# A change to a kernel

A Trainium2 kernel in raw Bass. Each change is traced through the code before it is run; then its result is given, and at the end why.

## The inputs

From the reference program:

~~~python
D_MODEL = 1024
BATCH = 1
SEQ = 512
DEPTH = 1
RET_HEADS = 4
RET_DK = 256
RET_DV = 512
RET_QK = RET_HEADS * RET_DK
RET_V = RET_HEADS * RET_DV
RET_CHUNK = 128
ROPE_BASE = 10000.0
LRU_WIDTH = 1536
LRU_BLOCKS = 8
LRU_BLOCK = LRU_WIDTH // LRU_BLOCKS
CONV_WIDTH = 4
LRU_C = 8.0
N_GROUPS = 4
EXPERTS_PER_GROUP = 8
N_EXPERTS = N_GROUPS * EXPERTS_PER_GROUP
TOP_K = 2
D_EXPERT = 512
MOE_ROWS = 128
IN_WIDTHS = (RET_QK, RET_QK, RET_V, RET_V, LRU_WIDTH, LRU_WIDTH, 2 * D_MODEL)
LN_EPS = 1e-5
DEEPNORM_ALPHA = (2.0 * DEPTH) ** 0.25
DEEPNORM_BETA = (8.0 * DEPTH) ** -0.25
kernel_name = 'hybrid_retention_rglru_hmoe_deepnorm'
~~~

The reference program's inputs, by name, type and shape:

~~~text
x: float32 [1, 512, 1024]
w_in: float32 [1, 1024, 11264]
b_merge: float32 [1, 2048]
conv_w: float32 [1, 4, 1536]
conv_b: float32 [1, 1536]
w_rg_r: float32 [1, 8, 192, 192]
b_rg_r: float32 [1, 1536]
w_rg_i: float32 [1, 8, 192, 192]
b_rg_i: float32 [1, 1536]
lru_lambda: float32 [1, 1536]
w_ret_o: float32 [1, 2048, 1024]
w_lru_o: float32 [1, 1536, 1024]
w_out: float32 [1, 1024, 1024]
ln1_g: float32 [1, 1024]
ln1_b: float32 [1, 1024]
w_group: float32 [1, 1024, 4]
b_group: float32 [1, 4]
w_exp_router: float32 [1, 1024, 32]
b_exp_router: float32 [1, 32]
w_e_gate: float32 [1, 32, 1024, 512]
w_e_up: float32 [1, 32, 1024, 512]
w_e_down: float32 [1, 32, 512, 1024]
ln2_g: float32 [1, 1024]
ln2_b: float32 [1, 1024]
~~~

## The kernel

This version passes the check below. Parts that the changes do not touch are left out, as marked.

~~~python
from contextlib import ExitStack
import numpy as np
import concourse.bass as bass
from concourse import mybir
F32 = mybir.dt.float32
F32R = mybir.dt.float32r
BF16 = mybir.dt.bfloat16
I32, U32 = mybir.dt.int32, mybir.dt.uint32
ALU = mybir.AluOpType
ACT = mybir.ActivationFunctionType
AX = mybir.AxisListType.X
ds = bass.ds
P = 128
TOKENS, D = 512, 1024
TT = TOKENS // P
KD = D // P
HEADS, DK, DV = 4, 256, 512
WIDTH, BLOCK = 1536, 192
WT = WIDTH // P
GROUPS, PER_GROUP, EXPERTS, FE = 4, 8, 32, 512
OFF_Q, OFF_K, OFF_V = 0, HEADS * DK, 2 * HEADS * DK
OFF_G = OFF_V + HEADS * DV
OFF_U = OFF_G + HEADS * DV
OFF_GATE = OFF_U + WIDTH
# ... lines 25 to 27 left out
ROWS = 64
# ... lines 29 to 33 left out
NEAR = 4
# ... lines 35 to 38 left out
V_CONV_W, V_CONV_B, V_BR, V_BI, V_LAM, V_MERGE, V_ROWS = 0, 48, 60, 72, 84, 96, 112
RING = 4
U_LRU = 0
U_GREC = U_LRU + 24
# ... lines 43 to 57 left out
class Unit:
    def __init__(self, base, j=0, i=0, per=0, ring=RING):
        assert per % ring == 0
        self.at = (base, i, per, ring)
        self.n = base + j + per * i
        self.j = j
        self.slot = (base + j) % ring
        self.fill = (base + j) // ring + (per // ring) * i + 1
    def ahead(self, d):
        base, i, per, ring = self.at
        return Unit(base, self.j + d, i, per, ring)
# ... lines 69 to 81 left out
def layer(nc, io, out):
    ctx = ExitStack()
    with ctx:
# ... lines 85 to 90 left out
        bank = ctx.enter_context(nc.psum_tensor("bank", [P, 8, 512], F32))
        xt_hi, xt_lo = at("xt_hi", 0, [P, KD, TOKENS], F32R), at("xt_lo", 16, [P, KD, TOKENS], F32R)
        raw = at("raw", 32, [P, RING, 1024])
        w_hi, w_lo = at("w_hi", 48, [P, RING, 1024], F32R), at("w_lo", 64, [P, RING, 1024], F32R)
        merge = at("merge", 80, [P, KD, TOKENS])
        x_rows = at("x_rows", 144, [P, TT, D])
        vec_rows = at("vec_rows", 160, [P, P])
# ... lines 98 to 146 left out
        def small(name, cols, dt=F32, size=4):
            t = at(name, c[0], [P, cols], dt)
            c[0] += (cols * size + 31) // 32 * 32 / 1024
            return t
        ident = small("ident", P)
        vec = small("vec", V_ROWS)
# ... lines 153 to 194 left out
        hi_done, split_done, units_done = sem("hi_done"), sem("split_done"), sem("units_done")
        vec_in, x_in, vec_turned, vec_ready = sem("vec_in"), [sem(f"x_in{t}") for t in range(TT)], sem("vec_turned"), sem("vec_ready")
        ident_ok, xt_turned, xt_hi_ok, xt_split = sem("ident_ok"), sem("xt_turned"), sem("xt_hi_ok"), sem("xt_split")
# ... lines 198 to 200 left out
        gelu_ok, gates_ok, tanh_ok, decay_ok, sqrt_ok, tail_ok, conv_read, lru_split = sem("gelu_ok"), sem("gates_ok"), sem("tanh_ok"), sem("decay_ok"), sem("sqrt_ok"), sem("tail_ok"), sem("conv_read"), sem("lru_split")
# ... lines 202 to 221 left out
        m_done = sem("m_done")
        xg_in, xe_turned, xe_ok = sem("xg_in"), sem("xe_turned"), sem("xe_ok")
        m_silu, h_ok, h_turned, ht_ok = sem("m_silu"), sem("h_ok"), sem("h_turned"), sem("ht_ok")
        pick_ok, yhi_ok, ylo_ok, z_made, z_added = sem("pick_ok"), sem("yhi_ok"), sem("ylo_ok"), sem("z_made"), sem("z_added")
        ovf_in, cur_w_ok, marks = sem("ovf_in"), sem("cur_w_ok"), sem("marks")
        pe_marks, x_idx_set = sem("pe_marks"), sem("x_idx_set")
        ln2_in = sem("ln2_in")
        f_mean, f_squares, f_std, f_ok, stored = (sem(n) for n in ("f_mean", "f_squares", "f_std", "f_ok", "stored"))
        eps_set, z_redone = sem("eps_set"), sem("z_redone")
        x2_hi_ok, x2_split = sem("x2_hi_ok"), sem("x2_split")
        w_in = io["w_in"][0].rearrange("(k p) n -> p k n", p=P)
        w_lru = io["w_lru_o"][0].rearrange("(k p) n -> p k n", p=P)
        w_ret = io["w_ret_o"][0].rearrange("(k p) n -> p k n", p=P)
        w_out = io["w_out"][0].rearrange("(k p) n -> k p n", p=P)
        w_gate = io["w_e_gate"][0].rearrange("e (a p b) n -> p e a (b n)", p=P, b=NEAR)
        w_up = io["w_e_up"][0].rearrange("e (a p b) n -> p e a (b n)", p=P, b=NEAR)
        w_down = io["w_e_down"][0].rearrange("e (h p b) n -> p e h (b n)", p=P, b=2)
        x_view = io["x"][0].rearrange("(t p) d -> t p d", p=P)
        out_view = out[0].rearrange("(t p) d -> t p d", p=P)
        def row(v):
            return v.rearrange("a n -> (a n)").partition_broadcast(P)
        block = ctx.enter_context(nc.Block())
        @block.sync
        def _(sp):
            def load(u, dst_cols, src, k):
                sp.wait_ge(split_done, u.n + 1)
                dst = raw[:, u.slot, 0:dst_cols].rearrange("p (k n) -> p k n", k=k)
# ... lines 249 to 257 stand in the diff
                for g, w in enumerate((io["w_rg_r"][0], io["w_rg_i"][0])):
                    a = w[ds(2 * s, 1)].rearrange("a i o -> (a i) o")
                    b = w[ds(2 * s + 1, 1)].rearrange("a i o -> (a i) o")
                    for rows, part, block in ((slice(0, P), 0, a[0:128]), (slice(0, 64), 2, a[128:192])):
                        for dst, src in [(0, slice(0, BLOCK))] if g == 0 else [(BLOCK, slice(P, BLOCK)), (BLOCK + 64, slice(0, P))]:
                            sp.dma_start(rg_raw[rows, part, dst:dst + src.stop - src.start], block[:, src]).then_inc(rg_in, 16)
                    for rows, part, block in ((slice(64, P), 2, b[0:64]), (slice(0, P), 1, b[64:192])):
                        for dst, src in [(BLOCK, slice(0, BLOCK))] if g == 0 else [(0, slice(64, BLOCK)), (P, slice(0, 64))]:
                            sp.dma_start(rg_raw[rows, part, dst:dst + src.stop - src.start], block[:, src]).then_inc(rg_in, 16)
            with sp.Fori(0, 2) as i:
                for half in range(2):
                    s = 2 * i + half
                    for j in range(3):
                        if half == 0 and j == 0:
                            with sp.If(i > 0):
                                load_cols(Unit(U_LRU, 0, i, 12), s * 384 + OFF_U)
                        else:
                            load_cols(Unit(U_LRU, 6 * half + j, i, 12), s * 384 + (OFF_U + P * j))
                    for j in range(3):
                        if j == 2:
                            load_gates(s)
                        load_cols(Unit(U_LRU, 6 * half + 3 + j, i, 12), s * 384 + (OFF_GATE + P * j))
            for k in range(KD):
                load_cols(Unit(U_GREC, k), OFF_MERGE + D + P * k)
            with sp.Fori(0, 4) as i:
                for cc in range(2):
                    for part_k in range(2):
                        load(Unit(U_LO, 2 * cc + part_k, i, 4), 768, w_lru[:, 6 * part_k:6 * part_k + 6, ds(i * 256 + cc * P, P)], 6)
            def load_qk(h, u):
                for j in range(4):
                    load_cols(u.ahead(j), h * DK + (OFF_Q + P * j if j < 2 else OFF_K + P * (j - 2)))
            def load_vg(h, u):
# ... lines 290 to 292 left out
                for j in range(4):
                    load_cols(u.ahead(4 + j), h * DV + (OFF_G + P * j))
# ... lines 295 to 304 left out
            for a in range(KD // NEAR):
                ks, rows_a = slice(NEAR * a, NEAR * a + NEAR), slice(P * NEAR * a, P * NEAR * (a + 1))
                sp.dma_start(w_rt_v[:, ks, 0:GROUPS], io["w_group"][0][rows_a].rearrange("(p b) n -> p b n", b=NEAR)).then_inc(router_in, 16)
                sp.dma_start(w_rt_v[:, ks, GROUPS:36], io["w_exp_router"][0][rows_a].rearrange("(p b) n -> p b n", b=NEAR)).then_inc(router_in, 16)
# ... lines 309 to 316 left out
            for k in range(KD):
                load_cols(Unit(U_GRET, k), OFF_MERGE + P * k)
            load_ret(HEADS - 1, Unit(U_RET3))
            for k in range(KD):
                u = Unit(U_OUT, k)
                sp.wait_ge(split_done, u.n + 1)
                sp.dma_start(raw[:, u.slot, :], w_out[k]).then_inc(loaded[u.slot], 16)
            def load_x2(t):
                sp.wait_ge(units_done, U_RET3 + t + 1 + RING)
# ... lines 326 to 374 left out
                with sp.Fori(0, MAX_OVERFLOW) as j:
                    with sp.If(n_over > j):
                        e = sp.value_load(ovf_row[0:1, ds(j + 16, 1)], min_val=0, max_val=EXPERTS - 1)
                        sp.wait_ge(m_done, 6 * j + M_END)
                        for half in range(2):
                            for x, w in enumerate((w_gate, w_up)):
                                sp.dma_start(m_raw[2 * half + x][:, :].rearrange("p (k n) -> p k n", k=1),
                                             expert(w, e, half, half + 1)).then_inc(ovf_in, 16)
                        for half in range(2):
                            sp.dma_start(m_raw[4 + half][:, :].rearrange("p (k n) -> p k n", k=1),
                                         expert(w_down, e, half, half + 1)).then_inc(ovf_in, 16)
            for t in range(TT):
                if t < TT - 1:
                    sp.wait_ge(f_ok, 2 * t + 2)
                    sp.dma_start(out_view[t], x2[:, t, :]).then_inc(stored, 16)
                else:
                    for half in range(2):
                        sp.wait_ge(f_ok, 2 * t + half + 1)
                        cols = slice(512 * half, 512 * half + 512)
                        sp.dma_start(out_view[t][:, cols], x2[:, t, cols]).then_inc(stored, 16)
            sp.wait_ge(stored, 16 * (TT + 1))
        @block.gpsimd
        def _(pool):
            steps = Steps(pool, pool_steps)
            pool.memset(ident[:, :], 0.0).then_inc(ident_ok, 1)
            pool.wait_ge(ident_ok, 1)
            pool.affine_select(out=ident[:, :], in_=ident[:, :], compare_op=ALU.not_equal, fill=1.0, base=0,
# ... lines 402 to 408 stand in the diff
            for k in range(KD):
                pool.wait_ge(gret_ok, k + 1)
                steps(pool.tensor_tensor(acc[:, k, :], acc[:, k, :], g_ret[:, k, :], ALU.mult))
                steps.wait()
                pool.tensor_tensor(acc[:, k, :], acc[:, k, :], merge[:, k, :], ALU.add).then_inc(acc_ok, 1)
            pool.wait_ge(proj_ok, 2 * TT)
            pool.iota(iota_g[:, :], pattern=[[1, 4]], base=-4, channel_multiplier=0, allow_small_or_imprecise_dtypes=True)
            pool.iota(iota_e[:, :], pattern=[[1, 8]], base=-8, channel_multiplier=0, allow_small_or_imprecise_dtypes=True)
            pool.iota(part[:, :], pattern=[[1, 1]], base=0, channel_multiplier=1, allow_small_or_imprecise_dtypes=True)
            pool.iota(over_c[:, :], pattern=[[1, OVER]], base=EXPERTS, channel_multiplier=0, allow_small_or_imprecise_dtypes=True)
            pool.iota(iota_r[:, :], pattern=[[1, ROWS]], base=0, channel_multiplier=0, allow_small_or_imprecise_dtypes=True)
            pool.iota(val_f[:, :], pattern=[[0, 2], [P, TT]], base=-NO_ROW, channel_multiplier=1, allow_small_or_imprecise_dtypes=True)
            pool.iota(val[:, :], pattern=[[0, 2], [P, TT]], base=0, channel_multiplier=1)
            pool.iota(iota_t[:, :], pattern=[[1, TOKENS]], base=0, channel_multiplier=0, allow_small_or_imprecise_dtypes=True)
            pool.memset(ones_bf[:, :], 1.0).then_inc(pads_ok, 1)
            pool.wait_ge(pads_ok, 1)
            pool.affine_select(out=tri_bf[:, :], in_=ones_bf[:, :], compare_op=ALU.is_gt, fill=0.0, base=0,
                               pattern=[[1, P]], channel_multiplier=-1).then_inc(consts_ok, 1)
            last_x = pool.to_reg(TOKENS - 1)
            def gather_rows(idx):
                pool.indirect_dma_start(xg[0:ROWS, :], None, x2_dram, bass.IndirectOffsetOnAxis(ap=idx, axis=0),
                                        bounds_check=last_x, oob_is_err=False).then_inc(xg_in, 16)
            pool.wait_ge(x2_stored, 16 * TT)
            pool.wait_ge(first_idx, 1)
            pool.wait_ge(xe_turned, 1)
            pool.memset(xg[0:ROWS, :], 0.0).then_inc(xg_clear, 1)
            pool.wait_ge(xg_clear, 1)
# ... lines 436 to 448 left out
                pool.wait_ge(z_made, 4 * LAST)
                with pool.Fori(0, MAX_OVERFLOW) as j:
                    with pool.If(n_over > j):
                        col = pool.value_load(ovf_row[0:1, ds(j, 1)], min_val=0, max_val=LIST_COLS - 1)
                        pool.wait_ge(xe_turned, j + EXPERTS)
                        pool.wait_ge(xg_in, 16 * j + 16 * (EXPERTS - 1))
                        pool.tensor_copy(x_idx[0:ROWS, :], lists[0:ROWS, ds(col, 1)]).then_inc(x_idx_set, 1)
                        pool.wait_ge(x_idx_set, j + 1)
                        pool.sem_inc(idx_ok, 1)
                        gather_rows(x_idx[0:ROWS, :])
        @block.scalar
        def _(act):
            def copy(dst, src):
                return act.activation(dst, src, ACT.Copy)
            def split_hi(u):
                act.wait_ge(loaded[u.slot], 16 * u.fill)
                act.wait_ge(units_done, u.n + 1)
                copy(w_hi[:, u.slot, :], raw[:, u.slot, :]).then_inc(hi_done, 1)
            def done(u):
                act.wait_ge(units_done, u.n + 1 + RING)
            act.sem_inc(tanh_ok, 3)
            act.sem_inc(sqrt_ok, 3)
            act.sem_inc(decay_ok, 3)
            vectors = [("conv_w", V_CONV_W, 48), ("conv_b", V_CONV_B, 12), ("b_rg_r", V_BR, 12),
                       ("b_rg_i", V_BI, 12), ("lru_lambda", V_LAM, 12), ("b_merge", V_MERGE, 16)]
            for name, r, n in vectors:
                src = io[name][0]
# ... lines 476 to 484 stand in the diff
            act.activation(cur[:, 12:24], cur[:, 0:12], ACT.Exp, scale=-1.0).then_inc(lam_e, 1)
            def tail_gates(s, b):
                def gate(dst, g, j, x, where, first):
                    act.wait_ge(rg_done, 6 * s + where + 6)
                    bias = cur_v[dst:dst + x.shape[0], b, 5 + g, j:j + 1]
                    ins = act.activation((r_t, i_t)[g][dst:dst + x.shape[0], j, :], x, ACT.Sigmoid, bias=bias)
                    if not first:
                        ins.then_inc(gates_ok, 1)
                act.wait_ge(tail_ok, 3 * s + 4)
                for g, x in ((0, bank[:, 0, :]), (1, bank[:, 6, :])):
                    gate(0, g, 0, x, 2 * g + 2, False)
                act.wait_ge(tail_ok, 3 * s + 5)
                gate(0, 0, 1, bank[0:64, 1, :], 6, True)
                gate(64, 0, 1, bank[64:128, 7, :], 6, False)
                gate(0, 1, 1, bank[64:128, 1, :], 6, True)
                gate(64, 1, 1, bank[0:64, 7, :], 6, False)
                act.wait_ge(tail_ok, 3 * s + 6)
                for g, x in ((0, bank[:, 2, :]), (1, bank[:, 3, :])):
                    gate(0, g, 2, x, 2 * g + 2, False)
            def tail_decay(s, b):
                act.wait_ge(lru_split, 3 * s + 3)
                for j in range(3):
                    act.wait_ge(gates_ok, 6 * s + 2 * j + 1 + 6)
                    act.activation(s_t[:, j, :], r_t[:, j, :], ACT.Tanh, scale=cur_rate[:, 6 * b + j:6 * b + j + 1]).then_inc(tanh_ok, 1)
                for j in range(3):
                    act.wait_ge(tanh_ok, 3 * s + j + 1 + 3)
                    act.activation(r_t[:, j, :], r_t[:, j, :], ACT.Exp, scale=cur_rate[:, 6 * b + 3 + j:6 * b + 4 + j]).then_inc(decay_ok, 1)
                for j in range(3):
                    act.activation(s_t[:, j, :], s_t[:, j, :], ACT.Sqrt).then_inc(sqrt_ok, 1)
            def evict_u(s, b, j, u):
# ... lines 515 to 517 left out
                copy(u_ext[:, j, 3:3 + TOKENS], bank[:, j, :])
                act.activation(conv[:, j, :], bank[:, j, :], ACT.Identity, bias=cur_v[:, b, 4, j:j + 1],
                               scale=cur_v[:, b, 3, j:j + 1]).then_inc(u_out, 1)
            with act.Fori(0, 2) as i:
                for half in range(2):
                    s = 2 * i + half
                    u = [Unit(U_LRU, 6 * half + j, i, 12) for j in range(6)]
# ... lines 525 to 540 left out
                    copy(rg_hi[:, :, :], rg_raw[:, :, :]).then_inc(rg_hi_ok, 1)
                    for j in range(3):
                        act.wait_ge(conv_ok, 3 * s + j + 1)
                        copy(conv_hi[:, j, :], conv[:, j, :]).then_inc(conv_hi_ok, 1)
# ... lines 545 to 552 left out
            def grec(k):
                done(Unit(U_GREC, k))
                act.activation(merge[:, k, :], bank[:, (4, 5, 2, 3)[k % 4], :], ACT.Sigmoid,
                               bias=vec[:, V_MERGE + KD + k:V_MERGE + KD + k + 1]).then_inc(grec_ok, 1)
# ... lines 557 to 568 left out
            def hi_qk(h, a, b):
                for x in range(a, b):
                    act.wait_ge(roped, 4 * h + x + 1)
                    act.wait_ge(scored, 4 * h + 4)
                    copy(qk_hi[:, x, :], rope_o[:, x, :]).then_inc(qk_hi_ok, 1)
            def hi_ret(h):
                for j in range(4):
                    act.wait_ge(retf_ok, 4 * h + j + 1)
                    act.wait_ge(pv_ok, 4 * h + 8)
                    copy(ret_hi[:, j, :], gated[:, j, :]).then_inc(ret_hi_ok, 1)
# ... lines 579 to 586 left out
            def act_vg(h, u):
# ... lines 588 to 591 left out
                for t in range(TT):
                    copy(v_hi[:, t, :], bank[:, 4 + t, :]).then_inc(v_hi_ok, 1)
                at_p = 0
                for k in range(TT):
                    w = TOKENS - k * P
                    act.wait_ge(masked_ok, 4 * h + k + 1)
                    copy(p_hi[:, at_p:at_p + w], p_f[:, at_p:at_p + w]).then_inc(p_hi_ok, 1)
# ... lines 599 to 617 left out
            for k in range(KD):
# ... lines 619 to 622 left out
                act.activation(g_ret[:, k, :], bank[:, k % 4, :], ACT.Sigmoid, bias=vec[:, V_MERGE + k:V_MERGE + k + 1]).then_inc(gret_ok, 1)
                if k == 3:
                    hi_ret(HEADS - 1)
            def split_out_hi(n):
# ... lines 627 to 629 left out
                act.wait_ge(loaded[u.slot], 16 * u.fill)
                act.wait_ge(units_done, U_RET3 + RING)
                copy(wo_hi[:, :, n - U_OUT, :], raw[:, u.slot, :].rearrange("p (b n) -> p b n", b=2)).then_inc(hi_done, 1)
            nxt = U_RET3 + 3
            for j in range(4):
# ... lines 635 to 637 left out
                for k in (2 * j, 2 * j + 1):
# ... lines 639 to 642 left out
                    for side in range(2):
                        last = copy(mrg[side][:, :, 0, k, :], acc[:, k, 256 * side:256 * side + 256].rearrange("p (t n) -> p t n", t=2))
                    last.then_inc(mrg_hi_ok, 1)
            assert nxt == U_END
            def x2t_out(t):
# ... lines 648 to 655 left out
                if t < TT - 1:
                    copy(x2_t[:, t % 2, :].rearrange("p (b n) -> p b n", b=2), bank[:, 4:6, :]).then_inc(x2t_ok, 1)
                else:
                    copy(x2_t[:, t % 2, 0:512], bank[:, 4, :]).then_inc(x2t_ok, 1)
                    act.wait_ge(x2_turned, 2 * TT)
                    copy(x2_t[:, t % 2, 512:1024], bank[:, 5, :]).then_inc(x2t_rest, 1)
                    act.wait_ge(x2_ok, TT + 1)
                    act.dma_start(x2_dram[t * P:(t + 1) * P, :], x2[:, t, :]).then_inc(x2_stored, 16)
            def order_rows(dst, given):
                for a in range(KD // NEAR):
                    cols = slice(P * NEAR * a, P * NEAR * (a + 1))
                    last = copy(stored_rows(dst[:, cols]), by_rows(given[:, cols]))
# ... lines 668 to 678 left out
            def xe_out(s):
                act.wait_ge(xe_turned, s + 1)
                copy(xe[:, :, :], bank_x[:, :, :]).then_inc(xe_ok, 1)
# ... lines 682 to 688 left out
            def ht_out(s, dst):
                act.wait_ge(h_turned, s + 1)
                copy(dst[:, :, :], bank_t[:, :, :]).then_inc(ht_ok, 1)
# ... lines 692 to 695 left out
            for half in range(2):
                copy(rows_0[:, 256 * half:256 * half + 256], bank[:, 4, 256 * half:256 * half + 256]).then_inc(rows_ok, 1)
            act.wait_ge(xe_turned, 1)
            for half, ok in enumerate((xe_ok, xe_rest)):
                copy(xe[:, 4 * half:4 * half + 4, :], bank[:, 5, :].rearrange("p (k h n) -> p h k n", h=2, n=ROWS)[:, half, :, :]).then_inc(ok, 1)
# ... lines 701 to 713 left out
            def rows_high(t):
                finished(gu_unit(LAST - 1))
                act.wait_ge(z_added, 4 * (LAST - 2) + t + 1)
                copy(x2_hi[:, t, :], x2[:, t, :]).then_inc(x2_hi_ok, 1)
# ... lines 718 to 738 left out
            for t in range(TT):
                mean, squares, std = (stats[:, 12 * t + x:12 * t + x + 1] for x in range(1, 4))
                scratch = unused[:, :].rearrange("q (c n) -> q c n", c=2)
                act.wait_ge(z_made, 4 * (LAST - 1) + t + 1)
                act.wait_ge(f_std, t + 1)
                act.activation(scratch, z_end[t], ACT.Identity, scale=-1.0 / D, accum_out=mean).then_inc(f_mean, 1)
                act.wait_ge(f_mean, t + 1)
                act.activation(scratch, scratch, ACT.Square, bias=mean, scale=-float(D), accum_out=squares).then_inc(f_squares, 1)
                act.wait_ge(f_squares, t + 1)
                act.activation(std, squares, ACT.Sqrt, bias=mv[:, 0:1], scale=1.0 / D).then_inc(f_std, 1)
        @block.vector
        def _(dve):
            step = Steps(dve, dve_steps)
            def tt(dst, a, b, op):
                return dve.tensor_tensor(dst, a, b, op)
            def sub(dst, a, b_r):
                return dve.tensor_tensor(dst, a, b_r.bitcast(F32), ALU.subtract)
            def split_lo(u):
                dve.wait_ge(hi_done, u.n + 1)
                sub(w_lo[:, u.slot, :], raw[:, u.slot, :], w_hi[:, u.slot, :]).then_inc(split_done, 1)
            def done(u):
                dve.wait_ge(units_done, u.n + 1 + RING)
            dve.sem_inc(split_done, RING)
            dve.sem_inc(rg_split, 1)
            dve.sem_inc(tail_ok, 6)
            dve.sem_inc(conv_read, 3)
            dve.sem_inc(lru_split, 3)
# ... lines 766 to 777 stand in the diff
                split_lo(Unit(U_LRU, j))
            dve.wait_ge(vec_ready, 1)
            lam, mag, e, s, s2, q = vec[:, V_LAM:V_LAM + 12], cur[:, 0:12], cur[:, 12:24], cur[:, 24:36], inv[:, 0:12], inv[:, 12:24]
            neg = inv[:, 24:36]
            step(dve.tensor_scalar(neg, lam, -1.0, None, ALU.mult))
            step.wait()
            tt(mag, lam, neg, ALU.max).then_inc(lam_e, 1)
            dve.wait_ge(lam_e, 2)
            step(dve.tensor_scalar(q, e, 2.0, None, ALU.add))
            step.wait()
            step(dve.reciprocal(s, q))
            step.wait()
            step(tt(s, s, e, ALU.mult))
            step.wait()
            step(tt(s2, s, s, ALU.mult))
            step.wait()
            step(dve.tensor_scalar(q, s2, 1.0 / 19, None, ALU.mult))
            for k in range(8, 0, -1):
                step.wait()
                step(dve.scalar_tensor_tensor(q, q, 1.0 / (2 * k + 1), s2, ALU.add, ALU.mult))
            step.wait()
            step(dve.scalar_tensor_tensor(q, q, 1.0, s, ALU.add, ALU.mult))
            step(dve.tensor_scalar(neg, neg, 0.0, 4.0, ALU.max, ALU.mult))
            step.wait()
            dve.scalar_tensor_tensor(rate[:, :], q, 8.0, neg, ALU.mult, ALU.add).then_inc(rate_ok, 1)
            dve.wait_ge(rate_ok, 1)
            def gated_input(s, j):
                dve.wait_ge(gates_ok, 6 * s + 2 * j + 2 + 6)
# ... lines 806 to 819 left out
            def lru_parts(s):
# ... lines 821 to 823 left out
                for j in range(3):
                    k = 3 * s + j
                    at_k = slice(k, k + 1) if isinstance(k, int) else ds(k, 1)
# ... lines 827 to 829 left out
                    sub(lo, s_t[:, j, :], h).then_inc(lru_split, 1)
# ... lines 831 to 838 left out
            vec_k = vec[:, 0:84].rearrange("p (k t) -> p k t", t=WT)
# ... lines 840 to 844 left out
            def lru_slots(i, half):
                s = 2 * i + half
                u = [Unit(U_LRU, 6 * half + j, i, 12) for j in range(6)]
# ... lines 848 to 873 left out
                sub(rg_lo[:, :, :], rg_raw[:, :, :], rg_hi[:, :, :]).then_inc(rg_split, 1)
                for j in range(3):
                    dve.wait_ge(conv_hi_ok, 3 * s + j + 1)
                    sub(conv_lo[:, j, :], conv[:, j, :], conv_hi[:, j, :]).then_inc(conv_split, 1)
# ... lines 878 to 912 left out
            def lo_qk(h, a):
                for x in (a, a + 1):
                    dve.wait_ge(qk_hi_ok, 4 * h + x + 1)
                    sub(qk_lo[:, x, :], rope_o[:, x, :], qk_hi[:, x, :]).then_inc(qk_split, 1)
# ... lines 917 to 920 left out
            def lo_ret(h):
                for j in range(4):
                    dve.wait_ge(ret_hi_ok, 4 * h + j + 1)
                    sub(ret_lo[:, j, :], gated[:, j, :], ret_hi[:, j, :]).then_inc(ret_split, 1)
# ... lines 925 to 941 left out
            def dve_vg(h, u):
                for j in range(4):
                    split_lo(u.ahead(j + 3))
                for t in range(TT):
                    dve.wait_ge(v_hi_ok, 4 * h + t + 1)
                    sub(v_lo[:, t, :], bank[:, 4 + t, :], v_hi[:, t, :]).then_inc(v_split, 1)
# ... lines 948 to 955 left out
                for k, (a, b) in enumerate(spans):
                    dve.wait_ge(p_hi_ok, 4 * h + k + 1)
                    sub(p_lo[:, a:b], p_f[:, a:b], p_hi[:, a:b]).then_inc(p_split, 1)
# ... lines 959 to 998 left out
            def split_out_lo(n):
                u = Unit(n)
                dve.wait_ge(hi_done, n + 1)
                if n < U_OUT:
                    sub(w_lo[:, u.slot, :], raw[:, u.slot, :], w_hi[:, u.slot, :]).then_inc(split_done, 1)
                else:
                    for half in range(2):
                        last = sub(wo_lo[half][:, n - U_OUT, :], raw[:, u.slot, 512 * half:512 * half + 512], wo_hi[:, half, n - U_OUT, :])
# ... lines 1007 to 1009 left out
            for j in range(4):
# ... lines 1011 to 1021 left out
                for k in pair:
                    dve.wait_ge(mrg_hi_ok, k + 1)
                    for side in range(2):
                        last = sub(mrg[side][:, :, 1, k, :], acc[:, k, 256 * side:256 * side + 256].rearrange("p (t n) -> p t n", t=2), mrg[side][:, :, 0, k, :])
# ... lines 1026 to 1030 left out
            def layer_norm(t, ln, mid, start, end, var, std, ok):
# ... lines 1032 to 1044 left out
                for c_ in range(2):
                    cols = slice(512 * c_, 512 * c_ + 512)
# ... lines 1047 to 1049 left out
                    last = dve.scalar_tensor_tensor(end(x2[:, t, cols]), start(mid[:, c_, :]), scale_v[:, 1:2], end(ln[:, 1, cols]), ALU.mult, ALU.add)
# ... lines 1051 to 1073 left out
            early, late = slice(0, TT - 1), slice(TT - 1, TT)
# ... lines 1075 to 1093 left out
            def mask(r):
                n = many(r) * GROUPS
                cols = slice(EXPERTS * r.start, EXPERTS * r.stop)
                step(dve.scalar_tensor_tensor(masked[:, cols].rearrange("p (g e) -> p g e", e=PER_GROUP),
                                              hot_g[:, GROUPS * r.start:GROUPS * r.stop].unsqueeze(2).to_broadcast([P, n, PER_GROUP]),
                                              -3.0e38, logit[:, cols].rearrange("p (g e) -> p g e", e=PER_GROUP), ALU.mult, ALU.add))
# ... lines 1100 to 1247 left out
            def add_z(a, first=False, tiles=range(TT)):
                for t in tiles:
# ... lines 1250 to 1255 left out
            def rows_low(t):
                dve.wait_ge(x2_hi_ok, t + 1)
                dve.wait_ge(z_added, 4 * (LAST - 2) + t + 1)
                sub(x2_lo[:, t, :], x2[:, t, :], x2_hi[:, t, :]).then_inc(x2_split, 1)
            for e in range(LAST):
                if e:
                    add_z(4 * (e - 1), e == 1, (0, 1))
                if e == LAST - 1:
                    dve.wait_ge(m_done, gu_unit(LAST - 1) + 2)
                    step(dve.tensor_copy(ident_r[:, :], ident[:, :]))
# ... lines 1266 to 1291 left out
                        dve.wait_ge(cur_w_ok, 2 * j + 2)
                        build_pick(pick, cur_t[:, 0:1])
                        gate_up_rows(j + EXPERTS)
                        y_low(j + EXPERTS, 1, y_lo, y_hi, cur_w[:, 0:1])
                        add_z(4 * j + 4 * LAST)
                dve.wait_ge(z_redone, TT)
            dve.wait_ge(ln2_in, 32)
            for t in range(TT):
                mean, std, std_inv = stats[:, 12 * t + 1:12 * t + 2], stats[:, 12 * t + 3:12 * t + 4], stats[:, 12 * t + 4:12 * t + 5]
                halves = [slice(512 * c_, 512 * c_ + 512) for c_ in range(2)]
                dve.wait_ge(f_mean, t + 1)
                for c_, cols in enumerate(halves):
                    step(dve.scalar_tensor_tensor(x2[:, t, cols].rearrange("q (p b) -> q p b", b=NEAR), z_end[t][:, c_, :].rearrange("q (b p) -> q p b", b=NEAR),
                                                  mean, ln2[:, 0, cols].rearrange("q (p b) -> q p b", b=NEAR), ALU.add, ALU.mult))
                dve.wait_ge(f_std, t + 2)
                step(dve.reciprocal(std_inv, std))
                step.wait()
                for cols in halves:
                    dve.scalar_tensor_tensor(x2[:, t, cols], x2[:, t, cols], std_inv, ln2[:, 1, cols], ALU.mult, ALU.add).then_inc(f_ok, 1)
        @block.tensor
        def _(pe):
            def products(dst, pairs, first=True, last=True):
                n = len(pairs)
                for x, (sh, sl, mh, ml) in enumerate(pairs):
                    pe.matmul(dst, sh, mh, start=first and x == 0, stop=False)
                    pe.matmul(dst, sh, ml, start=False, stop=False)
                    ins = pe.matmul(dst, sl, mh, start=False, stop=last and x == n - 1)
# ... lines 1319 to 1329 stand in the diff
            pe.sem_inc(units_done, RING)
            pe.sem_inc(rg_done, 6)
            pe.sem_inc(scored, 4)
            pe.sem_inc(pv_ok, 4)
            pe.sem_inc(turned, 4)
            pe.sem_inc(gates_ok, 6)
            pe.sem_inc(gelu_ok, 3)
            pe.sem_inc(normed_ok, 4)
            pe.wait_ge(ident_ok, 2)
# ... lines 1339 to 1359 stand in the diff
                    return part[:, at:at + P]
                def both_gates(part):
                    return part[:, P:2 * P]
                def whole(b, w_of, t):
                    hi, lo = w_of(rg_hi), w_of(rg_lo)
                    pe.matmul(bank[:, b, :], hi, conv_hi[:, t, :], start=True, stop=False)
                    pe.matmul(bank[:, b, :], hi, conv_lo[:, t, :], start=False, stop=False)
                    pe.matmul(bank[:, b, :], lo, conv_hi[:, t, :], start=False, stop=False)
                def half_rows(banks, w_of):
                    for x, (w, c_) in enumerate(((rg_hi, conv_hi), (rg_hi, conv_lo), (rg_lo, conv_hi))):
                        for block, b in enumerate(banks):
                            side = slice(64 * block, 64 * block + 64)
                            last = pe.matmul(bank[:, b, :], w_of(w, side, block), c_[side, 1, :], start=False, stop=x == 2)
                    last.then_inc(rg_done, 2)
                pe.wait_ge(rg_split, s + 2)
                pe.wait_ge(u_out, 3 * s + 1)
                pe.wait_ge(conv_split, 3 * s + 1)
                for g, b in ((0, 0), (1, 6)):
                    whole(b, lambda w, g=g: corner(w[:, 0, :], g, 0), 0)
                pe.wait_ge(u_out, 3 * s + 2)
                whole(1, lambda w: both_gates(w[:, 0, :]), 0)
                pe.wait_ge(u_out, 3 * s + 3)
                pe.wait_ge(gelu_ok, 3 * s + 1 + 3)
                pe.wait_ge(conv_split, 3 * s + 3)
                for g, b in ((0, 2), (1, 3)):
                    whole(b, lambda w, g=g: corner(w[:, 1, :], g, 1), 2)
                whole(7, lambda w: both_gates(w[:, 1, :]), 2)
                for g, banks in ((0, (0, 2)), (1, (6, 3))):
                    half_rows(banks, lambda w, side, block, g=g: corner(w[side, 2, :], g, block))
                half_rows((1, 7), lambda w, side, block: both_gates(w[side, 2, :]))
            for i in range(2):
# ... lines 1391 to 1398 stand in the diff
                            pe.wait_ge(gates_ok, 6 * s + 6)
                        cols_unit(Unit(U_LRU, 6 * half + 3 + j, i, 12), 3 + j)
                    rg_tiles(s)
            for k in range(KD):
                if k < 2:
                    pe.wait_ge(gelu_ok, 12 + 3)
                elif k < 4:
                    pe.wait_ge(gates_ok, 24 + 6)
                else:
                    pe.wait_ge(grec_ok, k - 3)
                cols_unit(Unit(U_GREC, k), (4, 5, 2, 3)[k % 4])
            pe.wait_ge(lru_split, WT + 3)
            pe.wait_ge(gates_ok, 24 + 6)
            with pe.Fori(0, 4) as i:
                for cc in range(2):
                    pe.wait_ge(lo_ok, 2 * i + cc + 1)
                    for j in range(2):
                        u = Unit(U_LO, 2 * cc + j, i, 4)
                        ready(u)
                        products(bank[:, cc, :], [(w_hi[:, u.slot, P * k:P * k + P], w_lo[:, u.slot, P * k:P * k + P],
                                                   lru_hi[:, 6 * j + k, :], lru_lo[:, 6 * j + k, :]) for k in range(6)],
                                 j == 0, j == 1).then_inc(units_done, 1)
            pe.wait_ge(lo_ok, 7 + 2)
            pe.wait_ge(grec_ok, KD)
            def pe_qk(h, u, ret=None):
                for j in range(4):
                    if j == 3 and ret is not None:
# ... lines 1426 to 1429 left out
                    cols_unit(u.ahead(j), j)
            def turn(h):
                pe.wait_ge(normed_ok, 4 * h + 8)
                for j in range(4):
                    pe.wait_ge(silu_ok, 4 * h + j + 1)
                    for t in range(TT):
                        last = pe.transpose(bank[:, 4 + j, P * t:P * t + P], normed[:, t, P * j:P * j + P], ident[:, :])
                    last.then_inc(turned, 1)
            def pe_vg(h, u):
                for m in range(4):
                    ready(u.ahead(m))
                    slot = u.ahead(m).slot
                    for t in range(TT):
                        if m == 0:
                            pe.wait_ge(ret_out, 8 * h + 4 + t + 1)
                        last = products(bank[:, 4 + t, :], [
                            (xt_hi[:, 2 * m + k, P * t:P * t + P], xt_lo[:, 2 * m + k, P * t:P * t + P],
                             w_hi[:, slot, DV * k:DV * k + DV], w_lo[:, slot, DV * k:DV * k + DV]) for k in range(2)], m == 0, m == 3)
                    last.then_inc(units_done, 1)
                pe.wait_ge(qk_split, 4 * h + 4)
                for c_ in range(TT):
                    q0 = P * c_
                    products(bank[:, c_, 0:TOKENS - q0], [(qk_hi[:, 2 + k, q0:q0 + P], qk_lo[:, 2 + k, q0:q0 + P],
                                                          qk_hi[:, k, q0:TOKENS], qk_lo[:, k, q0:TOKENS]) for k in range(2)]).then_inc(scored, 1)
                for j in range(4):
                    pe.wait_ge(v_split, 4 * h + j + 1)
                    cols_unit(u.ahead(4 + j), 4 + j)
                spans = [0, 512, 896, 1152]
                for t in range(TT):
                    pe.wait_ge(p_split, 4 * h + t + 1)
                    products(bank[:, t, :], [(p_hi[:, spans[k] + P * (t - k):spans[k] + P * (t - k) + P],
                                              p_lo[:, spans[k] + P * (t - k):spans[k] + P * (t - k) + P],
                                              v_hi[:, k, :], v_lo[:, k, :]) for k in range(t + 1)]).then_inc(pv_ok, 1)
            def pe_ret(h, u):
                pe.wait_ge(ret_split, 4 * h + 8)
                for j in range(4):
                    ready(u.ahead(j))
                    slot = u.ahead(j).slot
                    for k in (2 * j, 2 * j + 1):
                        if k >= 4:
                            pe.wait_ge(ret_out, 8 * h + k - 3 + 8)
                        last = products(bank[:, 4 + k % 4, :], [
                            (w_hi[:, slot, 256 * x + P * (k % 2):256 * x + P * (k % 2) + P],
                             w_lo[:, slot, 256 * x + P * (k % 2):256 * x + P * (k % 2) + P],
                             ret_hi[:, x, :], ret_lo[:, x, :]) for x in range(4)])
                    last.then_inc(units_done, 1)
# ... lines 1476 to 1481 left out
            for k in range(KD):
# ... lines 1483 to 1487 left out
                cols_unit(Unit(U_GRET, k), k % 4)
            pe_ret(HEADS - 1, Unit(U_RET3))
            def turn_x2(t):
# ... lines 1491 to 1493 left out
                for k in range(KD):
# ... lines 1495 to 1497 left out
                    last = pe.transpose(bank[:, 4 + k // 4, P * (k % 4):P * (k % 4) + P], x2[:, t, P * k:P * k + P], ident[:, :])
                    if k % 4 == 3:
                        last.then_inc(x2_turned, 1)
            def router(t):
                pe.wait_ge(x2t_ok, t + 1)
                pe.wait_ge(router_in, 96)
                for k in range(KD):
                    if t == TT - 1 and k == 4:
                        pe.wait_ge(x2t_rest, 1)
                    for side in (0, ROWS):
                        last = pe.matmul(bank[side:side + ROWS, 6 if t < TT - 1 else 1, 36 * t:36 * t + 36], x2_t[:, t % 2, P * k + side:P * k + side + ROWS],
                                         w_rt[:, 36 * k:36 * k + 36], start=k == 0, stop=k == KD - 1)
                last.then_inc(routed, 1)
            def project(half, t, ks):
                for k in ks:
# ... lines 1513 to 1515 left out
                    last = products(bank[:, t, :], [
                        (mrg[t // 2][:, t % 2, 0, k, :], mrg[t // 2][:, t % 2, 1, k, :],
                         wo_hi[:, half, k, :], wo_lo[half][:, k, :])], k == 0, k == KD - 1)
                if ks[-1] == KD - 1:
# ... lines 1520 to 1535 left out
            def keep_warm(n):
                for _ in range(n):
                    pe.matmul(bank[:, 0, 0:P], ident[:, :], ident[:, :], start=True, stop=True)
# ... lines 1539 to 1542 left out
            def rank(tiles):
                for t in tiles:
# ... lines 1545 to 1566 left out
            def lists_part(js):
                for j in js:
                    for side in (0, ROWS):
                        last = pe.matmul(bank[side:side + ROWS, 3, 0:2 * EXPERTS], hot_r[:, j, :], ids[:, j, :], start=j == 0, stop=j == 2 * TT - 1)
# ... lines 1571 to 1576 left out
            for k in range(NEAR):
                pe.wait_ge(rows_ok, 1 + k // 2)
                last = pe.transpose(bank[:, 5, P * k:P * k + P], rows_0[:, P * k:P * k + P], ident[:, :])
            last.then_inc(xe_turned, 1)
            lists_part(range(3, 2 * TT)).then_inc(first_built, 1)
            def turn_x(s):
# ... lines 1583 to 1585 left out
                for k in range(KD):
                    last = pe.transpose(bank_x[:, k, :], xg[0:ROWS, P * k:P * k + P], ident[0:ROWS, 0:ROWS])
# ... lines 1588 to 1590 left out
            def gate_up_half(half, gate, up):
                for k in range(4):
                    for side, w in ((0, gate), (ROWS, up)):
                        last = pe.matmul(bank[side:side + ROWS, 0, :], xe[:, 4 * half + k, :], w[:, FE * k:FE * k + FE],
# ... lines 1595 to 1608 left out
            def turn_h(s):
# ... lines 1610 to 1613 left out
                for k in range(FE // P):
                    last = pe.transpose(bank_t[:, k, :], h_rows[0:ROWS, P * k:P * k + P], ident[0:ROWS, 0:ROWS])
# ... lines 1616 to 1631 left out
            def combine(a, tiles, sources, first=False):
                for t in tiles:
                    if not (first and t < 2):
                        pe.wait_ge(z_added, a + (t - 1))
                    for x, (choose, high, low) in enumerate(sources):
                        for y in (high, low):
                            for b in range(2):
                                side = ROWS * b
                                last = pe.matmul(bank[:, (2 if t % 2 == 0 else 6) + b, :], choose[side:side + ROWS, P * t:P * t + P],
                                                 y[side:side + ROWS, :], start=x == 0 and y is high,
                                                 stop=x == len(sources) - 1 and y is low)
                    last.then_inc(z_made, 1)
            def combine_next(e, tiles):
                pe.wait_ge(ylo_ok, e + 1)
                pe.wait_ge(pick_ok, e + 1)
                combine(4 * e, tiles, [(pick, y_hi, y_lo)], e == 0)
# ... lines 1648 to 1651 left out
            pe.transpose(bank[0:1, 7, 256:256 + P], ovf_col[:, :], ident[:, :]).then_inc(ovf_turned, 1)
# ... lines 1653 to 1678 left out
            def finish_rows(t, last_expert, choose, high, low):
                for y in (high, low):
                    for b in range(2):
                        side = ROWS * b
                        last = pe.matmul(z_end[t][:, b, :], choose[side:side + ROWS, P * t:P * t + P], y[side:side + ROWS, :],
# ... lines 1684 to 1700 left out
            with pe.If(n_over > 0):
# ... lines 1702 to 1720 left out
                for t in range(TT):
                    for b in range(2):
                        last = pe.matmul(z_end[t][:, b, :], ident[:, :], x2[:, t, 512 * b:512 * b + 512], start=True, stop=True)
# ... lines 1724 to 1728 left out
    half = DK // 2
# ... lines 1730 to 1743 left out
    given.update(rope=rope, decay=decay)
# ... lines 1745 to 1752 left out
~~~

## The check

Each version is built for the chip and then run in the instruction-level simulator with its race detector on. The run must end, and the outputs must be finite and agree with the reference within bounds. A version can fail by a data race, a semaphore race, a deadlock, NaN or inf, wrong values, a read of memory that it has not written, or a refusal by the build. The simulator fills memory that was never written with NaN and refuses most reads of bytes that still belong to an earlier tile.

## Change 1, to the kernel above

~~~diff
--- before.py
+++ after.py
@@ -249,9 +249,8 @@
                 sp.dma_start(dst, src).then_inc(loaded[u.slot], 16)
             def load_cols(u, col):
                 load(u, 1024, w_in[:, :, ds(col, P)] if not isinstance(col, int) else w_in[:, :, col:col + P], KD)
+            load_cols(Unit(U_LRU), OFF_U)
             for t in range(TT):
-                if t == TT - 1:
-                    load_cols(Unit(U_LRU), OFF_U)
                 sp.dma_start(x_rows[:, t, :], x_view[t]).then_inc(x_in[t], 16)
             def load_gates(s):
                 sp.wait_ge(rg_split, s + 1)
@@ -402,7 +401,7 @@
                                pattern=[[-1, P]], channel_multiplier=1).then_inc(ident_ok, 1)
             pool.memset(lists[:, :], NO_ROW).then_inc(list_set, 1)
             pool.wait_ge(list_set, 1)
-            pool.wait_ge(xt_split, KD)
+            pool.wait_ge(xt_split, 2 * KD)
             pool.dma_start(list_dram.rearrange("(p n) a -> p (n a)", p=P), lists[:, 0:ROWS * LIST_COLS // P]).then_inc(list_empty, 16)
             pool.dma_start(list_w_dram.rearrange("(p n) a -> p (n a)", p=P), lists[:, 0:ROWS * LIST_COLS // P]).then_inc(list_empty, 16)
             pool.wait_ge(ret_out, 8 * HEADS)
@@ -476,9 +475,11 @@
                 src = src.rearrange("k (t p) -> (k t) p", p=P) if name == "conv_w" else src.rearrange("(t p) -> t p", p=P)
                 act.dma_start(vec_rows[r:r + n, :], src).then_inc(vec_in, 16)
             split_hi(Unit(U_LRU))
-            for k in range(KD):
-                act.wait_ge(xt_turned, k + 1)
-                copy(xt_hi[:, k, :], bank[:, k, :]).then_inc(xt_hi_ok, 1)
+            for side in range(2):
+                cols = slice(256 * side, 256 * side + 256)
+                for k in range(KD):
+                    act.wait_ge(xt_turned, KD * side + k + 1)
+                    copy(xt_hi[:, k, cols], bank[:, k, cols]).then_inc(xt_hi_ok, 1)
             for j in (1, 2):
                 split_hi(Unit(U_LRU, j))
             act.wait_ge(lam_e, 1)
@@ -766,12 +767,15 @@
             dve.sem_inc(lo_ok, 2)
             dve.sem_inc(ret_split, 4)
             dve.sem_inc(ret_out, 8)
-            dve.wait_ge(vec_turned, 1)
-            dve.tensor_copy(vec[:, :], bank[:, 7, 384:384 + V_ROWS]).then_inc(vec_ready, 1)
             split_lo(Unit(U_LRU))
-            for k in range(KD):
-                dve.wait_ge(xt_hi_ok, k + 1)
-                sub(xt_lo[:, k, :], bank[:, k, :], xt_hi[:, k, :]).then_inc(xt_split, 1)
+            for side in range(2):
+                cols = slice(256 * side, 256 * side + 256)
+                if side:
+                    dve.wait_ge(vec_turned, 1)
+                    dve.tensor_copy(vec[:, :], bank[:, 7, 384:384 + V_ROWS]).then_inc(vec_ready, 1)
+                for k in range(KD):
+                    dve.wait_ge(xt_hi_ok, KD * side + k + 1)
+                    sub(xt_lo[:, k, cols], bank[:, k, cols], xt_hi[:, k, cols]).then_inc(xt_split, 1)
             step(dve.memset(u_ext[:, :, 0:3], 0.0))
             step.wait()
             for j in (1, 2):
@@ -1319,11 +1323,9 @@
                 return ins
             def ready(u):
                 pe.wait_ge(split_done, u.n + 1 + RING)
-            def cols_unit(u, b, splitting=False):
+            def cols_unit(u, b):
                 ready(u)
                 for k in range(KD):
-                    if splitting:
-                        pe.wait_ge(xt_split, k + 1)
                     last = products(bank[:, b, :], [(w_hi[:, u.slot, P * k:P * k + P], w_lo[:, u.slot, P * k:P * k + P],
                                                      xt_hi[:, k, :], xt_lo[:, k, :])], k == 0, k == KD - 1)
                 last.then_inc(units_done, 1)
@@ -1339,21 +1341,33 @@
             def warm(n):
                 for _ in range(n):
                     pe.matmul(bank[:, 6, P * (TT - 1):P * TT], ident[:, :], ident[:, :], start=True, stop=True)
-            warm(7)
-            for t in range(TT):
-                if t == TT - 1:
-                    pe.wait_ge(vec_in, 96)
-                    pe.transpose(bank[:, 7, P * t:P * t + V_ROWS], vec_rows[0:V_ROWS, :], ident[0:V_ROWS, 0:V_ROWS]).then_inc(vec_turned, 1)
-                if t:
-                    warm((1, 1, 4)[t - 1])
-                pe.wait_ge(x_in[t], 16)
+            def turn_x_rows(tiles, counted):
                 for k in range(KD):
-                    if t == TT - 1 and k == KD - 1:
-                        pe.wait_ge(vec_ready, 1)
-                    last = pe.transpose(bank[:, k, P * t:P * t + P], x_rows[:, t, P * k:P * k + P], ident[:, :])
-                    if t == TT - 1:
+                    for t in tiles:
+                        if k == 0:
+                            pe.wait_ge(x_in[t], 16)
+                        if t == TT - 2 and k == KD - 1:
+                            pe.wait_ge(vec_ready, 1)
+                        last = pe.transpose(bank[:, k, P * t:P * t + P], x_rows[:, t, P * k:P * k + P], ident[:, :])
+                    if counted:
                         last.then_inc(xt_turned, 1)
-            pe.wait_ge(xt_split, 1)
+            def first_unit(side, ks):
+                u, cols = Unit(U_LRU), slice(256 * side, 256 * side + 256)
+                for k in ks:
+                    pe.wait_ge(xt_split, KD * side + k + 1)
+                    last = products(bank[:, 0, cols], [(w_hi[:, u.slot, P * k:P * k + P], w_lo[:, u.slot, P * k:P * k + P],
+                                                        xt_hi[:, k, cols], xt_lo[:, k, cols])], k == 0, k == KD - 1)
+                return last
+            warm(12)
+            turn_x_rows((0,), False)
+            warm(1)
+            turn_x_rows((1,), True)
+            ready(Unit(U_LRU))
+            first_unit(0, range(KD))
+            pe.wait_ge(vec_in, 96)
+            pe.transpose(bank[:, 7, P * (TT - 1):P * (TT - 1) + V_ROWS], vec_rows[0:V_ROWS, :], ident[0:V_ROWS, 0:V_ROWS]).then_inc(vec_turned, 1)
+            turn_x_rows((2, 3), True)
+            first_unit(1, range(KD)).then_inc(units_done, 1)
             def rg_tiles(s):
                 def corner(part, g, block):
                     at = 256 * g if block == 0 else 256 * (1 - g)
@@ -1391,8 +1405,9 @@
                 for half in range(2):
                     s = 2 * i + half
                     for j in range(3):
-                        pe.wait_ge(gates_ok, 6 * s + (1, 4, 5)[j])
-                        cols_unit(Unit(U_LRU, 6 * half + j, i, 12), j, half == 0 and j == 0)
+                        if s or j:
+                            pe.wait_ge(gates_ok, 6 * s + (1, 4, 5)[j])
+                            cols_unit(Unit(U_LRU, 6 * half + j, i, 12), j)
                     for j in range(3):
                         pe.wait_ge(gelu_ok, 3 * s + j + 1)
                         if j == 0:
~~~

### Trace

1. The hunks, in order.
- SP: `load_cols(Unit(U_LRU), OFF_U)` moves ahead of the four `x_rows` loads; touches `raw` slot 0, `loaded[0]`, `x_in[t]`.
- Pool: the wait on `xt_split` goes from 8 to 16.
- ACT: `xt_hi` copies become two sides of 256 columns out of banks 0..7; `xt_turned` waits 1..16, `xt_hi_ok` counts to 16.
- DVE: `xt_lo` is split the same way, `xt_split` counts to 16; the copy of `vec` from `bank[:, 7, 384:496]` moves to the start of side 1.
- PE: `cols_unit` loses `splitting` and its `xt_split` waits.
- PE: new `turn_x_rows` and `first_unit`; unit 0 accumulates in `bank[:, 0, cols]` by side; the `vec_rows` transpose moves between the sides.
- PE: the LRU loop skips s = 0, j = 0.

2. SP. `load` waits `split_done >= 1`, met by `dve.sem_inc(split_done, RING)`. The x loads have a semaphore each, and `turn_x_rows` waits `x_in[t] >= 16` at k == 0 before the first read of tile t. That wait covers the new issue order.

3. Counts. `turn_x_rows((0,), False)` adds nothing. `(1,)` counted gives `xt_turned` 1..8, `(2, 3)` gives 9..16, one per k. ACT waits 1..8, then 9..16; DVE waits `xt_hi_ok` likewise; `xt_split` ends at 16, which is the pool's `2 * KD`. `units_done` starts at 4 and `first_unit(1, ...)` makes it 5, the same single increment unit 0 gave before. Each of these semaphores has one incrementing engine, and the totals agree.

4. Can the waits form a cycle? PE: `ready(Unit(U_LRU))` needs `split_done >= 5`: ACT `split_hi` of unit 0 (needs `loaded[0] >= 16`, `units_done >= 1`), then DVE `split_lo`, both first on their queues. `first_unit(0)` needs `xt_split` 1..8, fed by side 0. PE then transposes `vec_rows` and raises `vec_turned`; DVE, at side 1, copies `vec` and raises `vec_ready`; PE needs it at t == 2, k == 7, after the increment. Every wait has its producer earlier in a chain, so no deadlock arises here.

5. Side 0, reads of the banks. ACT reads `bank[:, k, 0:256]` after `xt_turned >= k + 1`. The increment sits on the t = 1 transpose of bank k; the t = 0 transpose of that bank came earlier on PE, and the Trainium skill, "TensorE: Matmul & The Clock Gate", states that matmuls finish in program order. Columns 0:256 of bank k are complete. PE's later transposes of this pass go to banks k+1..7, so it has left bank k. DVE reads bank k after `xt_hi_ok >= k + 1`, once ACT's copy of it is complete and ACT is on bank k+1. `warm(12)` and `warm(1)` write bank 6, 384:512 before any counted transpose. Side 0 is ordered up to this point.

6. `first_unit(0)` writes `bank[:, 0, 0:256]` from k = 0, after `xt_split >= 1`. That count means both ACT and DVE have read bank 0, side 0. Its moving operands `xt_hi[:, k, 0:256]`, `xt_lo[:, k, 0:256]` are written before `xt_split >= k + 1`. The output is 256 fp32 columns in one bank, legal. After k = 7 PE has seen `xt_split >= 8`, so all side-0 reads of all eight banks precede the `vec_rows` transpose and `turn_x_rows((2, 3))`.

7. Do the side-1 transposes spoil the finished sum in `bank[:, 0, 0:256]`? At k = 0 they write 256:384 and 384:512 of bank 0, and `first_unit(1)` later opens with `start=True` on 256:512. The Trainium skill, "PSUM — Partial Sum Buffer", says a first matmul clears the written-bits of the bank and leaves the data. The side-0 group has stopped by then and nothing adds to 0:256 again. The side-1 group's first matmul waits `xt_split >= 9`, after ACT and DVE have read 256:512. Values in bank 0 come out whole.

8. The `vec` copy. PE writes `bank[:, 7, 384:496]` (3·128 = 384, +112) and raises `vec_turned`; DVE reads it after `vec_turned >= 1`. Who else touches bank 7 meanwhile? PE goes on to k = 0..6 in banks 0..6 with no wait on DVE; ACT follows on those banks. At k = 7 the loop runs t = 2 first: `t == TT - 2 and k == KD - 1` holds, so `pe.wait_ge(vec_ready, 1)` precedes the write to 256:384 and the write to 384:512. ACT reaches bank 7 only at `xt_turned >= 16`. The wait placed at t == 2 keeps PE off the bank until DVE has left it.

9. Side 1 against `first_unit(1)`. For k = 0, PE writes bank 0 after `xt_split >= 9`; ACT and DVE are then on banks 1..7 for the rest of side 1, and PE stays in bank 0. No two engines meet in one bank. PE has issued all side-1 transposes before, and ACT reads bank k only after `xt_turned >= 9 + k`, when PE has moved on to bank k+1.

10. The removed waits. `splitting` gave `xt_split >= k + 1` in `cols_unit`, and `pe.wait_ge(xt_split, 1)` is gone. `first_unit(1)` at k = 7 waits `xt_split >= 16` before any later PE instruction. So units j = 1, 2 (banks 1, 2) and j = 3..5 find both halves of `xt_hi`, `xt_lo` written and the banks read out. The skipped `gates_ok >= 1` was met by PE's own `pe.sem_inc(gates_ok, 6)`. In the printed `for i in range(2)`, s is a Python int, so `if s or j` drops only s = 0, j = 0; s = 2 (i = 1, half = 0) still runs its unit, now without the `xt_split` waits, long since passed.

11. Readers of unit 0's result. `evict_u` copies `bank[:, 0, :]`; its waits are in lines left out. On ACT it follows the side-1 copies and `split_hi` of units 1, 2, and the increment of `units_done` to 5 is attached to the last matmul of side 1, so both halves are complete at that count.

12. Readers of `vec`. DVE's `dve.wait_ge(vec_ready, 1)` before `lam` still follows the copy. ACT waits `lam_e >= 1`, raised by DVE after that point, before its printed bias reads. The vec copy's DVE neighbours are the side-0 k = 7 `sub` and the side-1 k = 0 `sub`; they share no bytes with `vec`. The reuse of `x_rows` and `vec_rows` space is governed by lines left out; the pool's list stores now wait for 16, after every transpose. Any other wait on `xt_split` with the old count would be in omitted lines and cannot be checked.

13. Weighing. The counts match, no cycle appears, and no printed pair of engines shares a bank unordered. The riskiest new access is PE's write into bank 7 at side 1 against DVE's read of `bank[:, 7, 384:496]`, closed by `pe.wait_ge(vec_ready, 1)` at t == 2, k == 7; next is the side-1 reuse of bank 0, closed by `pe.wait_ge(xt_split, KD * side + k + 1)`. The remaining risk lies in unprinted waits that may use an old count. The version is expected to pass.

Verdict before the run: it passes the check (chance of passing: 85 in 100).

### Result

The version passed the check. It also gave the right result on a Trainium2 chip.

## Why change 1 passed

A near version failed with a data race:

~~~text
PsumBankConflict: PSUM bank conflict (core 0): DVE READ(bank) and the earlier PE WRITE(bank) both use PSUM bank 7, partitions 0-31, and nothing orders them: the earlier instruction is PE instruction #69 and engine DVE is only synchronized with PE instructions through #54.
Prior Instruction I-4823 :  PE Matmult out=[dt.float32@bank_set+3840:[[4096, 128], [1, 128]]] in=[dt.float32@ident_138_set:[[128, 128], [1, 128]], dt.float32@x_rows_55_set+2944:[[4096, 128], [1, 128]]] start_tensor_calc=True stop_tensor_calc=True is_transpose=True tile_size=(128, 128) tile_position=(0, 0) 
[cut]
~~~

From that version to this one:

~~~diff
--- before.py
+++ after.py
@@ -1347,5 +1347,5 @@
                         if k == 0:
                             pe.wait_ge(x_in[t], 16)
-                        if t == TT - 1 and k == KD - 1:
+                        if t == TT - 2 and k == KD - 1:
                             pe.wait_ge(vec_ready, 1)
                         last = pe.transpose(bank[:, k, P * t:P * t + P], x_rows[:, t, P * k:P * k + P], ident[:, :])
~~~

The change is most exposed in PSUM bank 7, where `vec` is staged. PE transposes `vec_rows` into columns 384:496, DVE runs `dve.tensor_copy(vec[:, :], bank[:, 7, 384:384 + V_ROWS])` after `vec_turned`, and PE goes on into `turn_x_rows((2, 3), True)`. That loop runs k outside and t inside, so PE's next write to bank 7 is t = 2, k = 7, columns 256:384. `if t == TT - 2 and k == KD - 1: pe.wait_ge(vec_ready, 1)` holds PE back until the copy is complete.

The near version waited at `t == TT - 1`, which guards only the write to 384:512, the one that overlaps the copied columns. The message's transpose writes `bank_set+3840` = 7·512 + 256 and reads `x_rows_55_set+2944` = 2·1024 + 7·128: t = 2, k = 7. The DVE read is cut from the message; the instruction numbers show that it is the `vec` copy. PE instruction #54 is the `vec_rows` transpose that raises `vec_turned` (12 + 8 + 1 + 8 + 24 = 53 instructions precede it), and #69 is the fifteenth transpose after it, t = 2, k = 7. DVE's side-1 `sub` on bank 7 follows that transpose through `xt_hi_ok` and `xt_turned`, so it is not the read.

The deciding rule is in the message and in the Trainium skill, "PSUM — Partial Sum Buffer": two engines in one bank and quadrant collide even on disjoint columns. The original kernel also waits at `TT - 1`, but it raises `vec_turned` only after the t = 2 transposes were issued. The near version on a chip: not run.

The trace in hindsight. Step 8 decided it: it saw that t = 2 is PE's first return to bank 7 and that the wait on `vec_ready` precedes that write, the exact access the near version left open. Step 4 is wrong in one detail: `split_hi` of unit 0 is not first on ACT's queue, since the six DMAs into `vec_rows` precede it; they wait on nothing, so its conclusion stands. Steps 11 and 12 rested on left-out lines: the waits of `evict_u`, the reuse of the `x_rows` and `vec_rows` space, and any unprinted wait on `xt_split` with the old count of 8. The pass settles those doubts for the check, and the chip run gave the right result.

To carry over. When a change reorders the loops that transpose into PSUM while another engine still reads part of a bank, find PE's first write to that bank in the new order and check that the wait stands before it. A wait placed only before the write that overlaps the read columns is too late if PE writes other columns of that bank and quadrant before it while the other engine may still be reading.
